# A change to a kernel

A Trainium2 kernel in Tile for eight cores. Each change is traced through the code before it is run; then its result is given, and at the end why.

## The inputs

From the reference program:

~~~python
D_MODEL = 1024
BATCH = 1
SEQ = 1024
DEPTH = 1
CHUNK = 64
EPS = 1e-6
SB_HEADS = 8
SB_HEAD_DIM = 64
SB_WIDTH = SB_HEADS * SB_HEAD_DIM
SB_BLOCK = 128
DN_HEADS = 4
DN_HEAD_DIM = 128
DN_WIDTH = DN_HEADS * DN_HEAD_DIM
CONV_WIDTH = 4
DN_CHUNK = CHUNK
ADA_SCALE = 0.3
IN_SIZES = [SB_WIDTH] * 4 + [DN_WIDTH] * 4 + [DN_HEADS] * 2 + [D_MODEL] * 2
IN_COLS = sum(IN_SIZES)
IN_SPLITS = [int(s) for s in np.cumsum(IN_SIZES)[:-1]]
kernel_name = "hybrid_stickbreak_gated_deltanet_block"
_drawn_inputs = setup_float32
def setup_float32(seed: int = 0) -> dict:
    key = jax.random.key(0)
    ks = jax.random.split(key, 16)
    f32 = jnp.float32
    D = D_MODEL
    nrm = lambda k, shape, s: jax.random.normal(k, shape, f32) * s
    dt = jnp.exp(jax.random.uniform(ks[10], (DEPTH, DN_HEADS), f32, math.log(1e-3), math.log(1e-1)))
    return {
        "x": nrm(ks[0], (BATCH, SEQ, D), 1.0),
        "c": nrm(ks[1], (BATCH, D), 1.0),
        "ada_w": nrm(ks[2], (DEPTH, D, 3 * D), ADA_SCALE * D ** -0.5),
        "ada_b": nrm(ks[3], (DEPTH, 3 * D), 0.02),
        "norm_g": 1.0 + nrm(ks[4], (DEPTH, D), 0.02),
        "w_in": nrm(ks[5], (DEPTH, D, IN_COLS), D ** -0.5),
        "sb_q_g": 1.0 + nrm(ks[6], (DEPTH, SB_HEAD_DIM), 0.02),
        "sb_k_g": 1.0 + nrm(ks[7], (DEPTH, SB_HEAD_DIM), 0.02),
        "conv_w": nrm(ks[8], (DEPTH, CONV_WIDTH, 3 * DN_WIDTH), CONV_WIDTH ** -0.5),
        "dn_a_log": jnp.log(jax.random.uniform(ks[9], (DEPTH, DN_HEADS), f32, 1.0, 16.0)),
        "dn_dt_bias": dt + jnp.log(-jnp.expm1(-dt)),
        "dn_norm_g": 1.0 + nrm(ks[11], (DEPTH, DN_HEAD_DIM), 0.02),
        "w_branch_sb": nrm(ks[12], (DEPTH, SB_WIDTH, D), SB_WIDTH ** -0.5),
        "w_branch_dn": nrm(ks[13], (DEPTH, DN_WIDTH, D), DN_WIDTH ** -0.5),
        "w_out": nrm(ks[14], (DEPTH, D, D), D ** -0.5),
    }
def setup_float32(seed=0):
    import zlib
    import numpy as np
    out = dict(_drawn_inputs(seed))
    spreads = {}
    factors = {'ada_b': 6.337,
     'norm_g': 8.0,
     'sb_q_g': 8.0,
     'sb_k_g': 8.0,
     'dn_a_log': 6.049,
     'dn_dt_bias': 2.745,
     'dn_norm_g': 8.0}
    for name, (base, spread) in spreads.items():
        noise = np.random.default_rng([zlib.crc32(name.encode()), seed]).standard_normal(out[name].shape)
        drawn = base * np.exp(spread * noise) if base else spread * noise
        out[name] = __import__('jax').numpy.asarray(drawn.astype(out[name].dtype))
    for name, factor in factors.items():
        out[name] = (out[name] * factor).astype(out[name].dtype)
    return out
def setup_inputs():
    return {k: jnp.asarray(v).astype(jnp.bfloat16) for k, v in setup_float32(0).items()}
~~~

## The kernel

This version passes the check below. Parts that the changes do not touch are left out, as marked.

~~~python
import random
import numpy as np
import ml_dtypes
import concourse.bass as bass
from concourse import mybir
from concourse.libnrt import PhysicalAddress, get_dma_mask_from_physical, logical_to_physical_core_id
F32 = mybir.dt.float32
BF = mybir.dt.bfloat16
AF = mybir.ActivationFunctionType
OP = mybir.AluOpType
AX = mybir.AxisListType
GROUPS = [list(range(8))]
P = 128
def input_shard_spec():
    ax = ("core_a", "core_b", "hbm")
    return {"ada_w": (None, None, ax), "ada_b": (None, ax)}
class _Plan:
    LAT = 0.25
# ... lines 19 to 31 stand in the diff
        T_ = self.t
        self.succ = {n: [] for n in T_}
        for n, t in T_.items():
            for d in t["deps"]:
                self.succ[d].append(n)
        prio = {}
        def pr(n):
            if n not in prio:
                prio[n] = T_[n]["d"] + max([pr(m) + (self.LAT if T_[m]["e"] != T_[n]["e"] else 0) for m in self.succ[n]], default=0.0)
            return prio[n]
        psum = {k for t in T_.values() for k in t["ps"]}
        for n, t in T_.items():
            pr(n)
        for n, t in T_.items():
            prio[n] += t["b"] + (self.hold if t["e"] != "PE" and any(u in psum for u in t["u"]) else 0.0)
        self.base = prio
    def order(self):
# ... lines 49 to 58 stand in the diff
        u_end = {u: 0.0 for u in self.used}
        bank = [0.0] * 8
        where, order, out, end = {}, {}, [], {}
        free = dict(self.start)
        ready = [n for n in T_ if not todo[n]]
        while ready:
            bt = sorted((f, b) for b, f in enumerate(bank) if f is not None)
            best, cand = None, []
            for n in ready:
                t = T_[n]
                at = max(dep_t[n], free.get(t["e"], 0.0))
                k = len(t["ps"])
                if k:
                    k += t["sp"]
# ... lines 73 to 76 left out
                for tag, _ in t["sl"]:
# ... lines 78 to 90 left out
            a, n = max(((a, n) for a, n in cand if a <= best[0] + 0.12 and T_[n]["e"] == best[1]), key=lambda an: prio[an[1]])
            t = T_[n]
# ... lines 93 to 99 left out
            for tag, key in t["sl"]:
# ... lines 101 to 107 left out
            ready.remove(n)
            for m in self.succ[n]:
                todo[m] -= 1
                dep_t[m] = max(dep_t[m], e + (LAT if T_[m]["e"] != t["e"] else 0.0))
                if not todo[m]:
                    ready.append(m)
            out.append((a, n))
        self.end = end
        return out if len(out) == len(T_) else None
def _consts():
    i = np.arange(P)
    ident = (i[:, None] == i[None, :]).astype(np.float32)
# ... lines 120 to 122 left out
        same = (i[:, None] // (2 * b)) == (i[None, :] // (2 * b))
# ... lines 124 to 134 left out
    bf = np.concatenate([ident, ones, tri_incl.T] + masks + [sbmask, selk, selq, selq], axis=1)
    f = np.concatenate([tri_incl, strict, ones], axis=1)
    return bf.astype(ml_dtypes.bfloat16), f
def kernel(tc, ins, outs):
# ... lines 139 to 148 left out
    NB = cbf.shape[1]
    with tc.sbuf_pool(name="sb", bufs=1) as sb, tc.sbuf_pool(name="wk", bufs=2) as wk, \
            tc.psum_pool(name="ps", bufs=1) as psp:
        banks, psn = [], [0]
# ... lines 153 to 158 stand in the diff
        SP = mybir.EngineType.SP
        PE = mybir.EngineType.PE
        DVE = mybir.EngineType.DVE
        def gather(dst, src, **pat):
# ... lines 163 to 166 left out
        AGP = dict(repeat="R p f -> S p R f")
        A2A = dict(rearrange="R p (S f) -> S p (R f)")
# ... lines 169 to 176 left out
        xt = [T([P, 1024], BF, f"xt{i}") for i in range(4)]
# ... lines 178 to 186 left out
        for i in range(4):
            nc.sync.dma_start(out=xt[i][:], in_=x[bass.ds(half * 512 + 128 * i, 128), :])
# ... lines 189 to 195 left out
        nc.gpsimd.dma_start(out=adt[:, 0:1], in_=ins["dn_a_log"][0:1, bass.ds(head, 1)].broadcast_to([P, 1]))
        nc.gpsimd.dma_start(out=adt[:, 1:2], in_=ins["dn_dt_bias"][0:1, bass.ds(head, 1)].broadcast_to([P, 1]))
# ... lines 198 to 214 left out
        def gated_loads():
            nc.sync.dma_start(out=x8[0:1, 0:4], in_=hall[0:1, 0, 0, 0:4])
# ... lines 217 to 219 left out
        ident = cb[:, 0:P]
        onesb = cb[:, P:2 * P]
        trilb = cb[:, 2 * P:3 * P]
# ... lines 223 to 243 left out
        hall = T([P, 8, 8, P], BF, "hall")
        hw = T([P, 8, P], BF, "hw")
        def sqstat(eng, i):
            junk = wk.tile([P, 1024], BF, name="junk", tag="w", bufs=2)
            if eng == 0:
                nc.scalar.activation(junk[:], xt[i][:], AF.Square, accum_out=ss[:, i:i + 1])
            else:
                nc.vector.tensor_tensor_reduce(out=junk[:], in0=xt[i][:], in1=xt[i][:], scale=1.0, scalar=0.0,
                                               op0=OP.mult, op1=OP.add, accum_out=ss[:, i:i + 1])
        def rstd(lo, hi):
            nc.scalar.activation(rs[:, lo:hi], ss[:, lo:hi], AF.Ln, bias=eps[:], scale=1.0 / 1024)
            nc.scalar.activation(rs[:, lo:hi], rs[:, lo:hi], AF.Exp, scale=-0.5)
        dgr = [T([P, P], BF, f"dgr{i}") for i in range(4)]
        def prange(k):
            tp = ps([P, 512], name="tp")
            for q in range(4):
                nc.tensor.matmul(tp[:, q * P:(q + 1) * P], xt[q][:, k * P:(k + 1) * P], dgr[q][:], start=True, stop=True)
            if k % 2 == 0:
                nc.vector.tensor_scalar(out=hm[:, k, 4:516], in0=tp[:], scalar1=mod[:, 1, k:k + 1], scalar2=mod[:, 0, k:k + 1], op0=OP.mult, op1=OP.add)
            else:
                nc.scalar.activation(hm[:, k, 4:516], tp[:], AF.Identity, scale=mod[:, 1, k:k + 1], bias=mod[:, 0, k:k + 1])
        xhh = T([3, 1024], BF, "xhh")
        gqk = T([64, 1], F32, "gqk")
        gb = T([P, 1024], F32, "gb")
# ... lines 268 to 276 left out
        trl = T([P, 4, P], F32, "trl", tag="Bc")
        E = T([P, 4, P], BF, "E")
        Em = T([P, 4, P], BF, "Em")
        eg = T([P, 512], F32, "eg")
        ec = T([P, 3, 4], F32, "ec")
        pT = [T([P, 516], BF, f"pT{s}") for s in range(3)]
# ... lines 283 to 292 left out
        be = T([P, 4], F32, "be")
        kS = T([64, 1024], BF, "kS")
        qS = T([64, 1024], BF, "qS")
        zS = T([P, 8, 64], BF, "zS")
        rqs = T([P, 8], F32, "rqs")
        vzf = T([P, 8, P], BF, "vzf")
        def bc(a):
            return a.unsqueeze(2).broadcast_to([P, 4, P])
        nc.scalar.preload_act_table_set("natural_log_exp_and_others")
        smp = ps([P, 20], BF)
        nc.tensor.transpose(smp[:, 0:19], sm1[:], ident[0:19, 0:19])
# ... lines 304 to 316 left out
        warm = ps([P, 384], name="warm")
        for k in range(14):
            nc.tensor.matmul(warm[:], ident, xt[0][:, 0:384], start=True, stop=True)
        rstd(0, 4)
        for i in range(4):
            nc.vector.tensor_scalar_mul(dgr[i][:], ident, rs[:, i:i + 1])
# ... lines 323 to 335 left out
        rstd(9, 10)
        nc.vector.tensor_scalar_mul(xhh[:], xh[:], rs[0:3, 9:10])
        smT = T([P, 15], F32, "smT")
        nc.vector.tensor_copy(mod[:, 0, :], mcol[:, 0:8])
# ... lines 340 to 345 stand in the diff
        dg = T([P, 12, P], BF, "dg")
        for s in (1, 0, 2):
            for j in range(4):
                n = 3 * j + s
                nc.gpsimd.tensor_scalar(out=dg[:, n, :], in0=ident, scalar1=smT[:, n:n + 1], scalar2=0.0, op0=OP.mult, op1=OP.add)
        nc.gpsimd.tensor_copy(adf[:], adt[:])
        pps, sgs_, fr = {}, {}, {}
# ... lines 353 to 360 left out
        def f_ba():
            ba = zf[:, :, 128:136]
            nc.vector.tensor_copy(beta[:], ba[:, :, bass.ds(head, 1)].rearrange("p c o -> p (c o)"))
            nc.vector.tensor_copy(av[:], ba[:, :, bass.ds(head + 4, 1)].rearrange("p c o -> p (c o)"))
# ... lines 365 to 376 left out
        def f_ld2():
            nc.vector.tensor_add(t3[:], t3[:], t0[:])
            nc.vector.scalar_tensor_tensor(out=t3[:], in0=av[:], scalar=0.0, in1=t3[:], op0=OP.max, op1=OP.add)
            nc.vector.tensor_scalar(out=ld[:], in0=t3[:], scalar1=ea[:], scalar2=-1.0, op0=OP.mult, op1=OP.mult)
# ... lines 381 to 383 left out
        def f_tph():
            fr["tph"] = ps([P, 8, 4], BF)
            for k in range(8):
                nc.tensor.transpose(fr["tph"][:, k, 0:3], xhh[:, k * P:(k + 1) * P], ident[0:3, 0:3])
        hh = T([P, 8, 3], F32, "hh")
        def f_hh():
            nc.vector.tensor_tensor(out=hh[:], in0=fr["tph"][:, :, 0:3], in1=mod[:, 3, :].unsqueeze(2).broadcast_to([P, 8, 3]), op=OP.mult)
            nc.vector.tensor_tensor(out=hm[:, :, 1:4], in0=hh[:], in1=mod[:, 2, :].unsqueeze(2).broadcast_to([P, 8, 3]), op=OP.add)
        def proj(s, k0):
            if k0 == 0:
# ... lines 394 to 404 stand in the diff
                nc.tensor.matmul(fr["halo", s][:, 0:3], wdn[:, k, s, :], hm[:, k, 1:4], start=(k == 0), stop=(k == 7))
        def hcopy(s):
            nc.vector.tensor_copy(pT[s][:, 1:4], fr["halo", s][:, 0:3])
        def conv(s):
            cp = ps([P, 512])
            for j in range(4):
                nc.tensor.matmul(cp[:], dg[:, 3 * j + s, :], pT[s][:, 1 + j:513 + j], start=(j == 0), stop=(j == 3))
            pps[s] = cp
        def act_t(s):
            sg = wk.tile([P, 512], F32, name="sgc", tag="t512", bufs=3)
            nc.scalar.activation(sg[:], pps[s][:], AF.Tanh, scale=0.5)
            sgs_[s] = sg
        def act_m(s):
            nc.vector.scalar_tensor_tensor(out=cT[s][:], in0=sgs_[s][:], scalar=1.0, in1=pps[s][:], op0=OP.add, op1=OP.mult)
# ... lines 419 to 422 left out
        def f_gps():
            fr["gps"] = ps([P, 4, P], name="gps")
            for c in range(4):
                nc.tensor.matmul(fr["gps"][:, c, :], trl[:, c, :], strf, start=True, stop=True)
        def f_sqk():
            fr["sqk"] = wk.tile([P, 512], BF, name="sqk", tag="b512", bufs=3)
            nc.vector.tensor_tensor(out=fr["sqk"][:], in0=kT[:], in1=kT[:], op=OP.mult)
# ... lines 430 to 449 left out
        def f_m(c):
            nc.vector.scalar_tensor_tensor(out=M[:, c, :], in0=fr["kk"][:, c, :], scalar=bb[:, c:c + 1], in1=E[:, c, :], op0=OP.mult, op1=OP.mult)
        sbs = {}
        hv = hall[:].rearrange("p (h q) k i -> p q k h i", q=2)
        def proj_pieces(q):
            v = {}
            def qk(k0):
                if k0 == 0:
                    v["qk3"] = ps([P, 4, P], name="qk")
                    v["qk"] = v["qk3"][:].rearrange("p h i -> p (h i)")
                for k in range(k0, k0 + 2):
                    nc.tensor.matmul(v["qk3"][:], wsb[:, k, 0:2, :].rearrange("p a c -> p (a c)"), hv[:, q, k], start=(k == 0), stop=(k == 7))
            def sq():
                v["sqs"] = wk.tile([P, 512], BF, name="sqs", tag="b512", bufs=3)
                nc.scalar.activation(v["sqs"][:], v["qk"], AF.Square)
            def kn():
                v["kns"] = ps([64, 512], name="kns")
                nc.tensor.matmul(v["kns"][:], selk, v["sqs"][:], start=True, stop=True)
# ... lines 468 to 475 stand in the diff
                nc.scalar.activation(v["rks"][:], v["kns"][:], AF.Ln, bias=eps[0:64])
                nc.scalar.activation(v["rqt"][:], v["qns"][:], AF.Ln, bias=eps[:])
            def exps():
                nc.scalar.activation(v["rks"][:], v["rks"][:], AF.Exp, scale=-0.5)
                nc.scalar.activation(v["rqt"][:], v["rqt"][:], AF.Exp, scale=-0.5)
            def kfin():
                nc.vector.tensor_scalar_mul(rqs[:, q * 4:q * 4 + 4], v["rqt"][:], -0.125)
                nc.vector.scalar_tensor_tensor(out=kS[:, q * 512:q * 512 + 512], in0=v["qk"][0:64, :], scalar=gqk[:], in1=v["rks"][:], op0=OP.mult, op1=OP.mult)
            def vz(c):
                if c == 0:
# ... lines 486 to 493 stand in the diff
        st = {}
        kpb = [T([P, 1025], F32, f"kp{i}") for i in range(3)]
        for i in range(3):
            nc.gpsimd.memset(kpb[i][:, 1024:1025], 1.0)
        def p_wt(j):
            w = st[j, "w"]
            wtp = ps([P, 8, P], BF, name="wtp")
            for b in range(j + 1):
# ... lines 502 to 510 stand in the diff
            for b in range(j + 1):
                nc.tensor.matmul(ov[:], wT[:, b, :], vzf[:, b, 0:64], start=(b == 0), stop=(b == j))
            st[j, "ov"] = ov
        def p_os(j):
            nc.vector.tensor_mul(osb[:, (j % 4) * 2 + j // 4, :], st[j, "ov"][:], zS[:, j, :])
        dgt = T([P, 8, P], BF, "dgt")
        nc.gpsimd.tensor_tensor(out=dgt[:], in0=ident.unsqueeze(1).broadcast_to([P, 8, P]), in1=mcol[:, 16:24].unsqueeze(2).broadcast_to([P, 8, P]), op=OP.mult)
        def p_gbm(n):
# ... lines 519 to 526 stand in the diff
            mg = sbs["mg", g]
            for k in range(8):
                nc.tensor.matmul(mg[:, c, :], wm[g][:, k, c * P:(c + 1) * P], hw[:, k, :], start=(k == 0), stop=(k == 7))
        wbs = T([P, 4, 1024], BF, "wbs")
        wb2, wo = [None], [None, None]
        def load_wbd():
            wb2[0] = T([P, 4, 1024], BF, "wbd", tag="wdn")
            nc.sync.dma_start(out=wb2[0][:], in_=ins["w_branch_dn"][0].rearrange("(a p) n -> p a n", p=P))
        def load_wo(g):
            wo[g] = T([P, 4, 1024], BF, f"wo{g}", tag="hall" if g else "hm")
# ... lines 537 to 550 stand in the diff
        for c in range(4):
            add(f"zb{c}", "PE", 0.55, lambda c=c: f_zb(c), deps=[f"zb{c - 1}"] if c % 2 else [], uses=[f"zb_{c // 2}"] if c % 2 else [],
                alloc=None if c % 2 else ("Z", f"zb_{c // 2}"))
        for g in range(2):
            add(f"zf{g}", "DVE", 0.38, lambda g=g: f_zf(g), deps=[f"zb{2 * g + 1}"], uses=[f"zb_{g}"])
        add("ba", "DVE", 0.75, f_ba, deps=["zf0", "zf1"])
        add("be_", "ACT", 0.3, f_be, deps=["ba"])
# ... lines 558 to 562 left out
        add("beta", "DVE", 0.2, f_beta, deps=["be_"])
        add("Tth", "ACT", 1.28, lambda: nc.scalar.preload_act_table_set("exp_and_others"), deps=["t3_"])
        add("gqk", "DVE", 0.06, lambda: nc.vector.tensor_mul(gqk[:], smT[0:64, 12:13], smT[0:64, 13:14]))
        for s, rd in ((1, 14.0), (0, 15.5), (2, 17.0)):
# ... lines 567 to 576 stand in the diff
        add("E", "ACT", 0.5, lambda: nc.scalar.activation(E[:], fr["gps"][:], AF.Exp), deps=["gps", "Tth"], uses=["gps"])
        add("sqk", "DVE", 0.33, f_sqk, deps=["m1"], alloc=("b512", "sqk"))
        add("kqn", "PE", 0.12, f_kqn, deps=["sqk"], uses=["sqk"], alloc=("W", "kqn"))
        add("kk", "PE", 4 * U1, f_kk, deps=["m1"], alloc=("A", "kk"))
        add("bb", "DVE", 0.25, f_bb, deps=["kqn", "beta"], uses=["kqn"])
        add("rk", "POOL", 1.0, lambda: nc.gpsimd.tensor_tensor(out=rk[:], in0=rk[:], in1=mhalf[:, 0:4], op=OP.pow), deps=["bb"])
        add("br", "DVE", 0.08, lambda: nc.vector.scalar_tensor_tensor(out=br[:], in0=beta[:], scalar=0.5, in1=rk[:], op0=OP.mult, op1=OP.mult), deps=["rk", "beta"])
# ... lines 584 to 586 left out
        for c in range(4):
            add(f"M{c}", "DVE", 0.26, lambda c=c: f_m(c), deps=["kk", "bb", "E"], uses=["kk"])
        G2 = [P, 2, P]
        idb = ident.unsqueeze(1).broadcast_to(G2)
        Tm, Um, Ys, tl = [None, None], [None, None], [None, None], {}
        B = [T([P, 4, P], BF, f"B{l}") for l in range(7)]
        def b_0(g):
            nc.vector.tensor_tensor(out=B[0][:, 2 * g:2 * g + 2, :], in0=M[:, 2 * g:2 * g + 2, :], in1=msk[0].unsqueeze(1).broadcast_to([P, 2, P]), op=OP.mult)
        def b_l(l):
            nc.gpsimd.tensor_tensor(out=B[l][:], in0=M[:], in1=msk[l].unsqueeze(1).broadcast_to([P, 4, P]), op=OP.mult)
        for g in range(2):
            add(f"B0{g}", "DVE", 0.2, lambda g=g: b_0(g), deps=[f"M{2 * g}", f"M{2 * g + 1}"])
        for l in range(1, 7):
            add(f"B{l}", "POOL", 1.1, lambda l=l: b_l(l), deps=[f"B{l - 1}"] if l > 1 else [f"M{c}" for c in range(4)])
# ... lines 601 to 603 left out
                nc.tensor.matmul(tl[key][:, c, :], lhs(c), rhs(c), start=True, stop=True)
        def u_0(g):
            Um[g] = wk.tile(G2, BF, name="Um", tag=f"Um{g}")
            nc.vector.tensor_tensor(out=Um[g][:], in0=idb, in1=tl["b0", g][:], op=OP.subtract)
# ... lines 608 to 616 stand in the diff
            Um[g] = Un
        def t_a(l, g):
            Tn = wk.tile(G2, BF, name="Tm", tag=f"Tm{g}")
            nc.vector.tensor_tensor(out=Tn[:], in0=Tm[g][:], in1=tl["t", l, g][:], op=OP.add)
            Tm[g] = Tn
        for g in range(2):
            add(f"b0m{g}", "PE", 2 * U1, lambda g=g: mm2(("b0", g), lambda c: B[0][:, 2 * g + c, :], lambda c: ident), deps=[f"B0{g}"], alloc=("A", f"b0{g}"))
            add(f"U0{g}", "DVE", 0.3, lambda g=g: u_0(g), deps=[f"b0m{g}"], uses=[f"b0{g}"])
            add(f"T0{g}", "DVE", 0.2, lambda g=g: t_0(g), deps=[f"B0{g}"])
# ... lines 626 to 632 stand in the diff
                if l < 6:
                    add(f"tm{l}{g}", "PE", 2 * U1, lambda l=l, g=g: mm2(("t", l, g), lambda c: Ys[g][:, c, :], lambda c: Tm[g][:, c, :]),
                        deps=[f"Y{l}{g}", f"T{l - 1}{g}", f"um{l}{g}"], alloc=("A", f"t{l}{g}"))
                    add(f"T{l}{g}", "DVE", 0.34, lambda l=l, g=g: t_a(l, g), deps=[f"tm{l}{g}"], uses=[f"t{l}{g}"])
# ... lines 637 to 641 left out
        def tr4(key, src):
            tl[key] = ps([P, 4, P], BF, name=key)
            for c in range(4):
                nc.tensor.transpose(tl[key][:, c, :], src(c), ident)
        def c4(t_):
            return lambda c: t_[:, c * P:(c + 1) * P]
        def tab(n):
            return lambda: nc.scalar.preload_act_table_set(n)
# ... lines 650 to 656 stand in the diff
        add("sqq", "POOL", 1.1, f_sqq, deps=["m0"], alloc=("b512", "sqq"))
        add("ktm", "PE", 4 * U1, lambda: tr4("ktp", c4(kT)), deps=["m1"], alloc=("A", "ktp"))
        add("kv0", "DVE", 0.6, lambda: nc.vector.tensor_tensor(out=kv[:, :, 0, :], in0=tl["ktp"][:], in1=bc(be[:]), op=OP.mult), deps=["ktm", "be"], uses=["ktp"])
        add("Kt", "DVE", 0.6, lambda: nc.vector.tensor_tensor(out=Kt[:], in0=tl["ktp"][:], in1=bc(ec[:, 1, :]), op=OP.mult), deps=["ktm", "ec"], uses=["ktp"])
# ... lines 661 to 670 stand in the diff
                nc.tensor.matmul(tl["kq"][:, c, :], kT[:, c * P:(c + 1) * P], qT[:, c * P:(c + 1) * P], start=True, stop=True)
        add("kqm", "PE", 4 * U1, f_kq, deps=["m0", "m1"], alloc=("A", "kq"))
        add("inT", "DVE", 0.62, lambda: nc.vector.tensor_tensor(out=inT[:], in0=tl["kq"][:], in1=tl["ETs"][:].rearrange("p (c i) -> p c i", i=P), op=OP.mult),
            deps=["kqm", "ETs"], uses=["kq"])
# ... lines 675 to 677 left out
        add("egm", "PE", 0.95, f_eg, deps=["trl"], alloc=("A", "egp"))
        add("eg", "ACT", 0.53, lambda: nc.scalar.activation(eg[:], tl["eg"][:], AF.Exp), deps=["egm", "Tln"], uses=["egp"])
        add("qe", "POOL", 1.1, lambda: nc.gpsimd.tensor_tensor(out=qe[:], in0=qT[:], in1=eg[:], op=OP.mult), deps=["eg", "m0"])
# ... lines 681 to 684 left out
        add("qnm", "PE", 0.15, f_qn, deps=["sqq"], uses=["sqq"], alloc=("A", "qn"))
        add("rq0", "DVE", 0.08, lambda: nc.vector.tensor_scalar_add(rq[:], tl["qn"][:], 4e-6), deps=["qnm"], uses=["qn"])
        add("rq1", "POOL", 1.0, lambda: nc.gpsimd.tensor_tensor(out=rq[:], in0=rq[:], in1=mhalf[:, 0:4], op=OP.pow), deps=["rq0"])
# ... lines 688 to 694 left out
        WU = T([P, 4, 2, P], BF, "WU", tag="xt2")
        AT = T([P, 4, P], BF, "AT")
        Qh = T([P, 4, P], BF, "Qh")
        def f_wp(g):
            tl["wp", g] = ps([P, 2, 2, P], name="wp")
            for c in range(2):
                nc.tensor.matmul(tl["wp", g][:, c], Um[g][:, c, :], kv[:, 2 * g + c], start=True, stop=True)
        def f_ba(g):
            tl["ba", g] = ps([P, 2, 2, P], name="bap")
            for c in range(2):
                h_ = 2 * g + c
                nc.tensor.matmul(tl["ba", g][:, 1, c, :], Kt[:, h_, :], WU[:, h_, 1, :], start=True, stop=True)
# ... lines 707 to 738 stand in the diff
            nc.tensor.matmul(tl[key][:], a, b, start=True, stop=True)
        def f_sn(c):
            S[c + 1] = T([P, P], BF, f"S{c + 1}")
            nc.vector.tensor_tensor(out=S[c + 1][:], in0=tl["s", c][:], in1=tl["Bc"][:, c, :], op=OP.add)
        for c in range(1, 4):
            add(f"sm{c}", "PE", U1, lambda c=c: f_sp(("s", c), AT[:, c, :], S[c][:]), deps=[f"AT{c // 2}", f"S{c}"], alloc=("A", f"s{c}"))
            add(f"S{c + 1}", "DVE", 0.2, lambda c=c: f_sn(c), deps=[f"sm{c}", f"Bc{c // 2}"], uses=[f"s{c}"])
        add("sall", "CC", 2.2, lambda: gather(sall[:], S[4][:], **AGP), deps=["S4"])
        def f_qp():
            tl["qp"] = ps([P, 4, P], name="qp")
            for c in range(4):
                nc.tensor.matmul(tl["qp"][:, c, :], WU[:, c, 0, :], inT[:, c, :], start=True, stop=True)
        add("qpm", "PE", 4 * U1, f_qp, deps=["WU0", "WU1", "inT"], alloc=("A", "qp"))
# ... lines 752 to 759 left out
        def f_dn(c):
            nc.vector.tensor_tensor(out=D[c + 1][:], in0=tl["d", c][:], in1=tl["Bc"][:, c, :], op=OP.add)
        def f_oc(c):
            if c == 0:
                tl["op"] = ps([P, 4, P], name="op_")
            nc.tensor.matmul(tl["op"][:, c, :], inT[:, c, :], WU[:, c, 1, :], start=True, stop=False)
# ... lines 766 to 769 left out
        def f_og(c):
            nc.vector.scalar_tensor_tensor(out=og[:, bass.ds(half + 2 * c, 1), :].rearrange("p o f -> p (o f)"), in0=tl["op"][:, c, :], scalar=fo[:, c:c + 1], in1=zs[:, c, :], op0=OP.mult, op1=OP.mult)
        for c in range(4):
            if c < 3:
                add(f"dm{c}", "PE", U1, lambda c=c: f_sp(("d", c), AT[:, c, :], D[c][:]), deps=[f"D{c}", f"AT{c // 2}"], alloc=("A", f"d{c}"))
                add(f"D{c + 1}", "DVE", 0.2, lambda c=c: f_dn(c), deps=[f"dm{c}", f"Bc{c // 2}"], uses=[f"d{c}"])
            add(f"ocm{c}", "PE", 2 * U1, lambda c=c: f_oc(c), deps=[f"D{c}", "Qh", "WU1"] + ([f"ocm{c - 1}"] if c else []), uses=["op"] if c else [], alloc=None if c else ("C", "op"))
# ... lines 777 to 781 left out
        add("fo1", "POOL", 1.0, lambda: nc.gpsimd.tensor_tensor(out=fo[:], in0=fo[:], in1=mhalf[:, 0:4], op=OP.pow), deps=["fo0"])
# ... lines 783 to 786 left out
        add("rdn", "CC", 2.0, lambda: gather(rdn[:], og[:].rearrange("p a b -> p (a b)"), **A2A), deps=[f"og{c}" for c in range(4)])
# ... lines 788 to 795 left out
        def f_dt():
            tl["dtp"] = ps([P, 4, P], name="dtp")
            for h in range(4):
                for q in range(2):
                    nc.tensor.matmul(tl["dtp"][:, h, :], rdn[:, (2 * h + q) * P:(2 * h + q + 1) * P], ident, start=(q == 0), stop=(q == 1))
        add("dtm", "PE", 8 * U1, f_dt, deps=["rdn"], alloc=("A", "dtp"))
        add("dT", "DVE", 0.45, lambda: nc.vector.tensor_scalar_mul(dT[:], tl["dtp"][:], smT[:, 14:15]), deps=["dtm"], uses=["dtp"])
        for ct in range(8):
            g, c = ct // 4, ct % 4
            add(f"yd{ct}", "PE", 4 * U1, lambda ct=ct: d_y(ct), deps=["dT"] + ([f"yd{ct - 1}"] if ct else []), uses=[f"ydp{g}"] if c else [], alloc=None if c else ("A", f"ydp{g}"))
            if c == 3:
                add(f"ydT{g}", "DVE", 0.62, lambda g=g: nc.vector.tensor_tensor(out=ydT[:, 4 * g:4 * g + 4, :], in0=tl["yd", g][:], in1=sgm[:, 8 + 4 * g:12 + 4 * g, :], op=OP.mult),
                    deps=[f"yd{ct}", f"sgm{2 + g}"], uses=[f"ydp{g}"])
        for q in range(2):
            p_ = proj_pieces(q)
            for k in range(4):
                add(f"qk{q}{k}", "PE", 8 * U1, lambda p_=p_, k=k: p_["qk"](2 * k), deps=["hall"] + ([f"qk{q}{k - 1}"] if k else []), uses=[f"qk{q}"] if k else [],
                    alloc=None if k else ("Z", f"qk{q}"))
                add(f"vz{q}{k}", "PE", 8 * U1, lambda p_=p_, k=k: p_["vz"](k), deps=["hall"] + ([f"vz{q}{k - 1}"] if k else []), uses=[f"vz{q}"] if k else [],
# ... lines 815 to 825 stand in the diff
        add("wbs", "SP", 0.05, load_wbs, deps=["hall"])
        add("wbd", "SP", 0.05, load_wbd, deps=["wbs"] + lds)
        add("wo0", "SP", 0.05, lambda: load_wo(0), deps=["wbd", "hw", "hh"] + [f"zb{c}" for c in range(4)])
        add("wo1", "SP", 0.1, lambda: load_wo(1), deps=["wo0"] + [f"{a}{q}3" for a in ("qk", "vz") for q in range(2)])
        add("Tsig", "ACT", 1.28, tab("sigmoid_and_others"), deps=["exps0", "exps1", "eg", "ec", "E"])
        def f_sgs():
            tl["sgs"] = wk.tile([P, 8, 64], F32, name="sgs", tag="t512", bufs=3)
            nc.scalar.activation(tl["sgs"][:], vzf[:, :, 64:128], AF.Sigmoid)
        add("sgs", "ACT", 0.5, f_sgs, deps=["Tsig", "vc0", "vc1"], alloc=("t512", "sgs"))
        add("zS", "POOL", 1.1, lambda: nc.gpsimd.tensor_tensor(out=zS[:], in0=vzf[:, :, 64:128], in1=tl["sgs"][:], op=OP.mult), deps=["sgs"], uses=["sgs"])
        kpn = [0]
        def b_z(j, a):
            n = P * (j + 1)
            m = min(512, n - a)
            if a == 0:
                st[j] = kpb[kpn[0] % 3]
                kpn[0] += 1
            z = ps([P, 512], name="z")
            st[j, a] = z
            nc.tensor.matmul(z[:, 0:m], qS[:, j * P:(j + 1) * P], kS[:, a:a + m], start=True, stop=True)
        def b_sg(j, a):
            n = P * (j + 1)
            m = min(512, n - a)
            nc.scalar.activation(st[j][:, 1024 - n + a:1024 - n + a + m], st[j, a][:, 0:m], AF.Sigmoid, scale=rqs[:, j:j + 1])
        def b_scan(j, hi, lo):
            kp = st[j]
            o = 1024 - P * (j + 1)
            nc.vector.tensor_tensor_scan(out=kp[:, o + lo:o + hi][:, ::-1], data0=kp[:, o + lo:o + hi][:, ::-1], data1=sbmask[:, o + lo:o + hi][:, ::-1],
                                         initial=kp[:, o + hi:o + hi + 1], op0=OP.mult, op1=OP.max)
        def b_w(j):
            n = P * (j + 1)
            kp, o = st[j], 1024 - n
            st[j, "w"] = wk.tile([P, 1024], BF, name="w", tag="w")
            nc.gpsimd.tensor_tensor(out=st[j, "w"][:, 0:n], in0=kp[:, o + 1:1025], in1=kp[:, o:1024], op=OP.subtract)
        for j in range(7, -1, -1):
# ... lines 861 to 863 left out
            for a in range(0, n, 512):
                m = min(512, n - a)
                add(f"z{j}{a}", "PE", m / 128 * U1 * 1.4 + 0.05, lambda j=j, a=a: b_z(j, a), deps=kd + ([f"z{j}0"] if a else []), uses=[kp_] if a else [],
                    alloc=("Z", f"z{j}{a}"), alloc2=None if a else ("kp", kp_))
# ... lines 868 to 872 left out
                    deps=([prev] if prev else []) + [f"sg{j}{a}" for a in range(0, n, 512) if a < hi and a + 512 > lo], uses=[kp_])
                prev = f"sc{j}{lo}"
            add(f"w{j}", "POOL", 0.06 + n * 0.0019, lambda j=j: b_w(j), deps=[prev], uses=[kp_], alloc=("w", f"wk{j}"))
            add(f"wt{j}", "PE", (j + 1) * U1 * 1.3, lambda j=j: p_wt(j), deps=[f"w{j}"], uses=[f"wk{j}"], alloc=("W", f"wtp{j}"), alloc2=("wT", f"wTk{j}"))
# ... lines 877 to 890 stand in the diff
                    alloc=None if c else ("C", f"mgp{g}"), spare=2, ready=36.0 + 3.3 * i)
            add(f"sgm{g}", "ACT", 0.5, lambda g=g: nc.scalar.activation(sgm[:, 4 * g:4 * g + 4, :], sbs["mg", g][:], AF.Sigmoid), deps=[f"mg{g}3", "Tsig"], uses=[f"mgp{g}"])
        sT = T([P, 4, P], BF, "sT")
        ysT = T([P, 8, P], BF, "ysT", tag="xt0")
        def s_y(ct):
            g, c = ct // 4, ct % 4
            if c == 0:
                tl["ys", g] = ps([P, 4, P], name="ysp")
# ... lines 899 to 905 stand in the diff
            if c == 3:
                add(f"ysT{g}", "DVE", 0.62, lambda g=g: nc.vector.tensor_tensor(out=ysT[:, 4 * g:4 * g + 4, :], in0=tl["ys", g][:], in1=sgm[:, 4 * g:4 * g + 4, :], op=OP.mult),
                    deps=[f"ys{ct}", f"sgm{g}"], uses=[f"ysp{g}"])
                add(f"yT{g}", "DVE", 0.35, lambda g=g: nc.vector.tensor_tensor(out=ysT[:, 4 * g:4 * g + 4, :], in0=ysT[:, 4 * g:4 * g + 4, :], in1=ydT[:, 4 * g:4 * g + 4, :], op=OP.add),
                    deps=[f"ysT{g}", f"ydT{g}"])
# ... lines 911 to 916 left out
        def f_tmp(n):
            tl["tmp", n] = wk.tile([P, 256], F32, name="tmp", tag="t512", bufs=3)
            nc.vector.tensor_tensor(out=tl["tmp", n][:], in0=tl["fp", n][:], in1=gb[:, 256 * n:256 * n + 256], op=OP.mult)
        for n in range(4):
            for k in (0, 4):
                add(f"fp{n}{k}", "PE", 8 * U1, lambda n=n, k=k: f_fp(n, k), deps=["wo1", f"yT{k // 4}"] + ([f"fp{n}0"] if k else []), uses=[f"fpp{n}"] if k else [],
                    alloc=None if k else ("A", f"fpp{n}"))
            add(f"tmp{n}", "DVE", 0.37, lambda n=n: f_tmp(n), deps=[f"fp{n}4", f"gb{n // 2}"], uses=[f"fpp{n}"], alloc=("t512", f"tmpk{n}"))
            add(f"fin{n}", "DVE", 0.33, lambda n=n: nc.vector.tensor_tensor(out=fin[n][:], in0=tl["tmp", n][:], in1=x8[:, 256 * n:256 * n + 256], op=OP.add),
                deps=[f"tmp{n}"], uses=[f"tmpk{n}"])
# ... lines 927 to 933 stand in the diff
            emit(pl.t[n])
        region.__exit__(None, None, None)
        ov_ = out[0].rearrange("(q h p) d -> p q h d", p=P, q=2)
# ... lines 937 to 954 left out
~~~

## The check

Each version is built for the chip and then run in the instruction-level simulator with its race detector on. The run must end, and the outputs must be finite and agree with the reference within bounds. A version can fail by a data race, a semaphore race, a deadlock, NaN or inf, wrong values, a read of memory that it has not written, or a refusal by the build. The simulator fills memory that was never written with NaN and refuses most reads of bytes that still belong to an earlier tile. Tile gives a tile its slot at its first write; tiles of one tag take their slots in the order in which the code first writes them, while other ready work may be reordered; a deadlock over slots is found when the kernel is built.

## Change 1, to the kernel above

~~~diff
--- before.py
+++ after.py
@@ -19,13 +19,13 @@
     def __init__(self, bufs, start, seeds=(), hold=4.0):
         self.bufs, self.start, self.t, self.used = bufs, start, {}, {}
         self.seeds, self.hold = seeds, hold
-    def add(self, name, eng, dur, fn, deps=(), uses=(), alloc=None, alloc2=None, ready=0.0, bias=0.0, spare=0):
+    def add(self, name, eng, dur, fn, deps=(), uses=(), alloc=None, alloc2=None, ready=0.0, bias=0.0, spare=0, alt=None):
         assert name not in self.t, name
         alloc = [a for a in (alloc, alloc2) if a]
         uses = tuple(uses) + tuple(a[1] for a in alloc)
         ps = [k for tag, k in alloc if tag in "AZWC"]
         sl = [(tag, k) for tag, k in alloc if tag not in "AZWC"]
-        self.t[name] = dict(n=name, e=eng, d=dur, f=fn, deps=tuple(deps), ps=ps, sl=sl, u=uses, r=ready, b=bias, sp=spare)
+        self.t[name] = dict(n=name, e=eng, d=dur, f=fn, deps=tuple(deps), ps=ps, sl=sl, u=uses, r=ready, b=bias, sp=spare, alt=alt, e0=eng, d0=dur)
         for u in uses:
             self.used.setdefault(u, []).append(name)
     def prepare(self):
@@ -49,10 +49,17 @@
         T_, LAT, bufs = self.t, self.LAT, self.bufs
         prio = dict(self.base)
         names = list(T_)
+        alts = [n for n in names if T_[n]["alt"]]
+        flip = {n: False for n in alts}
         for sd in self.seeds:
             rng = random.Random(sd)
             for _ in range(rng.choice((1, 2, 4, 12, 40, 300))):
                 prio[rng.choice(names)] += rng.gauss(0.0, 4.0)
+            if rng.random() < 0.5:
+                n = rng.choice(alts)
+                flip[n] = not flip[n]
+        for n in alts:
+            T_[n]["e"], T_[n]["d"] = T_[n]["alt"] if flip[n] else (T_[n]["e0"], T_[n]["d0"])
         todo = {n: len(t["deps"]) for n, t in T_.items()}
         dep_t = {n: t["r"] for n, t in T_.items()}
         users = {u: len(v) for u, v in self.used.items()}
@@ -153,6 +160,8 @@
         def ps(shape, dt=F32, name="ps"):
             psn[0] += 1
             return psp.tile(shape, dt, tag=f"ps{psn[0]}", name=name, offset=2048 * (banks.pop(0) if banks else psn[0] % 8))
+        def cp(e, out_, in_):
+            (nc.scalar.copy if e == "ACT" else nc.vector.tensor_copy)(out_, in_)
         def T(shape, dt, name, tag=None):
             return sb.tile(shape, dt, name=name, tag=tag or name)
         ACT = mybir.EngineType.Activation
@@ -340,6 +349,9 @@
         nc.vector.scalar_tensor_tensor(out=mod[:, 1, :], in0=mcol[:, 8:16], scalar=1.0, in1=ng, op0=OP.add, op1=OP.mult)
         for k in range(8):
             prange(k)
+        warm2 = ps([P, 384], name="warm2")
+        for k in range(13):
+            nc.tensor.matmul(warm2[:], ident, xt[0][:, 0:384], start=True, stop=True)
         smq = ps([P, 16], BF)
         nc.tensor.transpose(smq[:, 0:15], sm[:], ident[0:15, 0:15])
         nc.vector.tensor_copy(smT[:], smq[:, 0:15])
@@ -394,11 +406,8 @@
                 pps[s] = ps([P, 512])
             for k in range(k0, k0 + 4):
                 nc.tensor.matmul(pps[s][:], wdn[:, k, s, :], hm[:, k, 4:516], start=(k == 0), stop=(k == 7))
-        def pcopy(s):
-            if s == 2:
-                nc.scalar.copy(pT[s][:, 4:516], pps[s][:])
-            else:
-                nc.vector.tensor_copy(pT[s][:, 4:516], pps[s][:])
+        def pcopy(s, e):
+            cp(e, pT[s][:, 4:516], pps[s][:])
         def halo_mm(s):
             fr["halo", s] = ps([P, 4])
             for k in range(8):
@@ -468,8 +477,8 @@
                 v["qns"] = ps([P, 4], name="qns")
                 for c in range(4):
                     nc.tensor.matmul(v["qns"][:, c:c + 1], v["sqs"][:, c * P:(c + 1) * P], selq, start=True, stop=True)
-            def qcopy():
-                nc.scalar.copy(qS[:, q * 512:q * 512 + 512], v["qk"][64:128, :])
+            def qcopy(e):
+                cp(e, qS[:, q * 512:q * 512 + 512], v["qk"][64:128, :])
             def lns():
                 v["rks"] = wk.tile([64, 512], F32, name="rks", tag="t512", bufs=3)
                 v["rqt"] = wk.tile([P, 4], F32, name="rqt")
@@ -486,8 +495,8 @@
                     v["vz"] = ps([P, 4, P], name="vz")
                 for k in range(8):
                     nc.tensor.matmul(v["vz"][:, c, :], hall[:, 2 * c + q, k, :], wsb[:, k, 2:4, :].rearrange("p a c -> p (a c)"), start=(k == 0), stop=(k == 7))
-            def vcopy():
-                nc.scalar.copy(vzf[:, q * 4:q * 4 + 4, :], v["vz"][:])
+            def vcopy(e):
+                cp(e, vzf[:, q * 4:q * 4 + 4, :], v["vz"][:])
             return dict(qk=qk, sq=sq, kn=kn, qcopy=qcopy, lns=lns, exps=exps, kfin=kfin, vz=vz, vcopy=vcopy)
         osb = T([P, 8, 64], BF, "osb")
         sgm = T([P, 16, P], BF, "sgm")
@@ -502,9 +511,9 @@
                 nc.tensor.transpose(wtp[:, b, :], w[:, b * P:(b + 1) * P], ident)
             st[j, "wT"] = wk.tile([P, 8, P], BF, name="wT")
             st[j, "wtp"] = wtp
-        def p_wc(j, a):
-            e = min(a + 4, j + 1)
-            nc.scalar.copy(st[j, "wT"][:, a:e, :], st[j, "wtp"][:, a:e, :])
+        def p_wc(j, a, e):
+            b = min(a + 4, j + 1)
+            cp(e, st[j, "wT"][:, a:b, :], st[j, "wtp"][:, a:b, :])
         def p_ov(j):
             wT = st[j, "wT"]
             ov = ps([P, 64], name="ov")
@@ -519,8 +528,8 @@
             dgf = dgt[:].rearrange("p k i -> p (k i)")
             sbs["gb", n] = ps([P, 512], name="gbp")
             nc.tensor.matmul(sbs["gb", n][:], onesb, dgf[:, 512 * n:512 * n + 512], start=True, stop=True)
-        def p_gbc(n):
-            nc.scalar.copy(gb[:, 512 * n:512 * n + 512], sbs["gb", n][:])
+        def p_gbc(n, e):
+            cp(e, gb[:, 512 * n:512 * n + 512], sbs["gb", n][:])
         def p_mg(g, c):
             if c == 0:
                 sbs["mg", g] = ps([P, 4, P], name="mg")
@@ -537,14 +546,14 @@
             nc.sync.dma_start(out=wo[g][:], in_=ins["w_out"][0][512 * g:512 * g + 512].rearrange("(a p) n -> p a n", p=P))
         U1 = 0.066
         pl = _Plan({"kp": 3, "w": 2, "wT": 2, "t512": 3, "b512": 3},
-                   {"PE": 14.0, "DVE": 14.1, "ACT": 14.1, "POOL": 15.5}, seeds=(975054, 704556, 995440, 888266, 458073, 154008, 623884, 880173, 380954, 654798, 437045, 679285, 749150, 866053, 386625, 712101, 701411, 629259, 380849, 833046, 452351, 77303, 685423, 831925, 586849, 65681, 189048, 979031, 145763, 230827, 776921, 741771, 350630, 243610, 945422, 390907, 208596, 138774, 945754, 957946, 258646, 587585, 870506, 289820, 200355))
+                   {"PE": 14.4, "DVE": 14.5, "ACT": 14.3, "POOL": 18.7}, seeds=(930240, 174175, 940563, 110667, 827398, 288757, 762492, 929116, 477299, 297755, 375941, 460931, 142992, 621024, 10574, 873089, 179088, 129149, 125707, 348234, 183366, 256109, 516783, 584605, 420743, 342225, 612259, 943965, 937309, 703137, 220809, 751534, 601423, 705861, 61180, 121544, 96708, 174411, 950584, 887516, 790921, 744796, 952301, 493331, 95682))
         add = pl.add
         held = {}
         def f_hall():
             gather(hall[:].rearrange("p r k i -> p r (k i)"), hw[:].rearrange("p k i -> p (k i)"), **AGP)
             gated_loads()
         add("hw", "DVE", 0.45, lambda: nc.vector.tensor_copy(hw[:], hm[:, :, bass.ds(head * 128 + 4, 128)]), bias=99)
-        add("hall", "CC", 10.8, f_hall, deps=["hw"])
+        add("hall", "CC", 12.2, f_hall, deps=["hw"])
         add("modh", "DVE", 0.08, lambda: nc.vector.tensor_scalar_mul(mod[:, 2:4, :], mod[:, 0:2, :], halfm[:]))
         add("tph", "PE", 0.25, f_tph, alloc=("W", "tph"))
         add("hh", "DVE", 0.25, f_hh, deps=["tph", "modh"], uses=["tph"])
@@ -567,10 +576,11 @@
             for k in (0, 4):
                 add(f"pj{s}{k}", "PE", 1.04, lambda s=s, k=k: proj(s, k), deps=[f"pj{s}0"] if k else [], uses=[f"pp{s}"] if k else [],
                     alloc=None if k else ("A", f"pp{s}"), ready=rd)
-            add(f"pc{s}", "ACT" if s == 2 else "DVE", 0.52 if s == 2 else 0.65, lambda s=s: pcopy(s), deps=[f"pj{s}4"], uses=[f"pp{s}"])
+            add(f"pc{s}", "ACT" if s == 2 else "DVE", 0.52 if s == 2 else 0.65, lambda e, s=s: pcopy(s, e), deps=[f"pj{s}4"], uses=[f"pp{s}"],
+                alt=("DVE", 0.65) if s == 2 else ("ACT", 0.52))
             add(f"hl{s}", "PE", 0.28, lambda s=s: halo_mm(s), deps=["hh"], alloc=("C", f"halo{s}"), ready=rd)
             add(f"hc{s}", "DVE", 0.07, lambda s=s: hcopy(s), deps=[f"hl{s}"], uses=[f"halo{s}"])
-            add(f"cv{s}", "PE", 1.04, lambda s=s: conv(s), deps=[f"pc{s}", f"hc{s}"], alloc=("A", f"cp{s}"))
+            add(f"cv{s}", "PE", 1.04, lambda s=s: conv(s), deps=[f"pc{s}", f"hc{s}"], alloc=("A", f"cp{s}"), ready={1: 16.3, 0: 17.6, 2: 18.9}[s])
             add(f"t{s}", "ACT", 0.5, lambda s=s: act_t(s), deps=[f"cv{s}", "Tth"], uses=[f"cp{s}"], alloc=("t512", f"sgc{s}"))
             add(f"m{s}", "DVE", 0.62, lambda s=s: act_m(s), deps=[f"t{s}"], uses=[f"cp{s}", f"sgc{s}"])
         add("gps", "PE", 1.05, f_gps, deps=["trl"], alloc=("A", "gps"))
@@ -608,9 +618,12 @@
         def t_0(g):
             Tm[g] = wk.tile(G2, BF, name="Tm", tag=f"Tm{g}")
             nc.vector.tensor_tensor(out=Tm[g][:], in0=idb, in1=B[0][:, 2 * g:2 * g + 2, :], op=OP.subtract)
-        def y_c(l, g):
+        def y_c(l, g, e):
             Ys[g] = wk.tile(G2, BF, name="Y", tag=f"Y{g}")
-            nc.scalar.mul(Ys[g][:], tl["y", l, g][:], -1.0)
+            if e == "ACT":
+                nc.scalar.mul(Ys[g][:], tl["y", l, g][:], -1.0)
+            else:
+                nc.vector.tensor_scalar_mul(Ys[g][:], tl["y", l, g][:], -1.0)
         def u_a(l, g):
             Un = wk.tile(G2, BF, name="Um", tag=f"Um{g}")
             nc.vector.tensor_tensor(out=Un[:], in0=Um[g][:], in1=tl["u", l, g][:], op=OP.add)
@@ -626,7 +639,7 @@
             for l in range(1, 7):
                 add(f"ym{l}{g}", "PE", 2 * U1, lambda l=l, g=g: mm2(("y", l, g), lambda c: B[l][:, 2 * g + c, :], lambda c: Um[g][:, c, :]),
                     deps=[f"U{l - 1}{g}", f"B{l}"], alloc=("A", f"y{l}{g}"))
-                add(f"Y{l}{g}", "ACT", 0.28, lambda l=l, g=g: y_c(l, g), deps=[f"ym{l}{g}"], uses=[f"y{l}{g}"])
+                add(f"Y{l}{g}", "ACT", 0.28, lambda e, l=l, g=g: y_c(l, g, e), deps=[f"ym{l}{g}"], uses=[f"y{l}{g}"], alt=("DVE", 0.33))
                 add(f"um{l}{g}", "PE", 2 * U1, lambda l=l, g=g: mm2(("u", l, g), lambda c: Tm[g][:, c, :], lambda c: Ys[g][:, c, :]),
                     deps=[f"Y{l}{g}", f"T{l - 1}{g}"], alloc=("A", f"u{l}{g}"))
                 last = [f"um{l}{g}"]
@@ -650,7 +663,7 @@
         add("Tln", "ACT", 1.28, tab("natural_log_exp_and_others"), deps=["t0", "t1", "t2", "sgz"])
         add("be", "DVE", 0.08, lambda: nc.vector.scalar_tensor_tensor(out=be[:], in0=ec[:, 0, :], scalar=-1.0, in1=bb[:], op0=OP.mult, op1=OP.mult), deps=["ec", "bb"])
         add("zs2", "DVE", 0.6, lambda: nc.vector.scalar_tensor_tensor(out=zs[:], in0=fr["sgz"][:], scalar=1.0, in1=zf[:, :, 0:128], op0=OP.add, op1=OP.mult), deps=["sgz"], uses=["sgz"])
-        add("Em", "DVE", 0.35, lambda: nc.vector.tensor_tensor(out=Em[:], in0=E[:], in1=trilb.unsqueeze(1).broadcast_to([P, 4, P]), op=OP.mult), deps=["E"])
+        add("Em", "DVE", 0.35, lambda e: (nc.vector if e == "DVE" else nc.gpsimd).tensor_tensor(out=Em[:], in0=E[:], in1=trilb.unsqueeze(1).broadcast_to([P, 4, P]), op=OP.mult), deps=["E"], alt=("POOL", 1.15))
         def f_sqq():
             tl["sqq"] = wk.tile([P, 512], BF, name="sqq", tag="b512", bufs=3)
             nc.gpsimd.tensor_tensor(out=tl["sqq"][:], in0=qT[:], in1=qT[:], op=OP.mult)
@@ -661,10 +674,10 @@
         add("vtm", "PE", 4 * U1, lambda: tr4("vtp", c4(vT)), deps=["m2"], alloc=("A", "vtp"))
         add("kv1", "DVE", 0.6, lambda: nc.vector.tensor_tensor(out=kv[:, :, 1, :], in0=tl["vtp"][:], in1=bc(br[:]), op=OP.mult), deps=["vtm", "br"], uses=["vtp"])
         add("etm", "PE", 4 * U1, lambda: tr4("etp", lambda c: Em[:, c, :]), deps=["Em"], alloc=("A", "etp"))
-        def f_ets():
+        def f_ets(e):
             tl["ETs"] = T([P, 512], BF, "ETs", tag="B0")
-            nc.scalar.copy(tl["ETs"][:].rearrange("p (c i) -> p c i", i=P), tl["etp"][:])
-        add("ETs", "ACT", 0.5, f_ets, deps=["etm", "b0m0", "b0m1", "T00", "T01", "B1"], uses=["etp"])
+            cp(e, tl["ETs"][:].rearrange("p (c i) -> p c i", i=P), tl["etp"][:])
+        add("ETs", "ACT", 0.5, f_ets, deps=["etm", "b0m0", "b0m1", "T00", "T01", "B1"], uses=["etp"], alt=("DVE", 0.42))
         def f_kq():
             tl["kq"] = ps([P, 4, P], name="kq")
             for c in range(4):
@@ -707,32 +720,29 @@
                 nc.tensor.matmul(tl["ba", g][:, 0, c, :], WU[:, h_, 0, :], Kt[:, h_, :], start=True, stop=False)
                 nc.tensor.matmul(tl["ba", g][:, 0, c, :], ident, dgl[:, h_, :], start=False, stop=True)
         S = [None] * 5
-        def f_s1():
+        def f_s1(e):
             S[1] = T([P, P], BF, "S1")
-            nc.scalar.copy(S[1][:], tl["ba", 0][:, 1, 0, :])
+            cp(e, S[1][:], tl["ba", 0][:, 1, 0, :])
         dgl = T([P, 4, P], BF, "dgl")
         add("dgl", "POOL", 1.1, lambda: nc.gpsimd.tensor_tensor(out=dgl[:], in0=ident.unsqueeze(1).broadcast_to([P, 4, P]), in1=bc(ec[:, 2, :]), op=OP.mult), deps=["ec"])
-        def f_at(g):
-            if g == 0:
-                nc.vector.tensor_copy(AT[:, 0:2, :], tl["ba", 0][:, 0])
-            else:
-                nc.scalar.copy(AT[:, 2:4, :], tl["ba", 1][:, 0])
-        def f_bc(g):
+        def f_at(g, e):
+            cp(e, AT[:, 2 * g:2 * g + 2, :], tl["ba", g][:, 0])
+        def f_bc(g, e):
             if g == 0:
                 tl["Bc"] = T([P, 4, P], F32, "Bc")
-            nc.scalar.copy(tl["Bc"][:, 2 * g:2 * g + 2, :], tl["ba", g][:, 1])
+            cp(e, tl["Bc"][:, 2 * g:2 * g + 2, :], tl["ba", g][:, 1])
         for g in range(2):
             add(f"wpm{g}", "PE", 4 * U1, lambda g=g: f_wp(g), deps=[f"U6{g}", "kv0", "kv1"], alloc=("A", f"wp{g}"))
             if g == 0:
-                add("WU0", "ACT", 0.5, lambda: nc.scalar.copy(WU[:, 0:2], tl["wp", 0][:]), deps=["wpm0"], uses=["wp0"])
+                add("WU0", "ACT", 0.5, lambda e: cp(e, WU[:, 0:2], tl["wp", 0][:]), deps=["wpm0"], uses=["wp0"], alt=("DVE", 0.6))
             else:
-                add("WU1", "DVE", 0.6, lambda: nc.vector.tensor_copy(WU[:, 2:4], tl["wp", 1][:]), deps=["wpm1"], uses=["wp1"])
+                add("WU1", "DVE", 0.6, lambda e: cp(e, WU[:, 2:4], tl["wp", 1][:]), deps=["wpm1"], uses=["wp1"], alt=("ACT", 0.5))
             add(f"bam{g}", "PE", 6 * U1, lambda g=g: f_ba(g), deps=[f"WU{g}", "Kt", "dgl"], alloc=("A", f"ba{g}"))
-        add("S1", "ACT", 0.25, f_s1, deps=["bam0"], uses=["ba0"])
+        add("S1", "ACT", 0.25, f_s1, deps=["bam0"], uses=["ba0"], alt=("DVE", 0.2))
         for g in range(2):
-            add(f"AT{g}", "ACT" if g else "DVE", 0.33, lambda g=g: f_at(g), deps=[f"bam{g}"], uses=[f"ba{g}"])
-        add("Bc0", "ACT", 0.4, lambda: f_bc(0), deps=["bam0", "egm", "gps", "S1"], uses=["ba0"])
-        add("Bc1", "ACT", 0.4, lambda: f_bc(1), deps=["bam1", "Bc0"], uses=["ba1"])
+            add(f"AT{g}", "ACT" if g else "DVE", 0.33, lambda e, g=g: f_at(g, e), deps=[f"bam{g}"], uses=[f"ba{g}"], alt=("DVE" if g else "ACT", 0.33))
+        add("Bc0", "ACT", 0.4, lambda e: f_bc(0, e), deps=["bam0", "egm", "gps"], uses=["ba0"], alt=("DVE", 0.35))
+        add("Bc1", "ACT", 0.4, lambda e: f_bc(1, e), deps=["bam1", "Bc0"], uses=["ba1"], alt=("DVE", 0.35))
         sall = T([P, 8, P], BF, "sall")
         def f_sp(key, a, b):
             tl[key] = ps([P, P], name="sp")
@@ -815,11 +825,11 @@
                     alloc=None if k else ("C", f"vz{q}"), spare=2)
             add(f"sq{q}", "ACT", 0.55, p_["sq"], deps=[f"qk{q}3"], uses=[f"qk{q}"], alloc=("b512", f"sqs{q}"))
             add(f"kn{q}", "PE", 0.45, p_["kn"], deps=[f"sq{q}"], uses=[f"sqs{q}"], alloc=("A", f"kns{q}"), alloc2=("W", f"qns{q}"))
-            add(f"qc{q}", "ACT", 0.5, p_["qcopy"], deps=[f"qk{q}3"], uses=[f"qk{q}"])
+            add(f"qc{q}", "ACT", 0.5, p_["qcopy"], deps=[f"qk{q}3"], uses=[f"qk{q}"], alt=("DVE", 0.6))
             add(f"lns{q}", "ACT", 0.7, p_["lns"], deps=[f"kn{q}", "Tln"], uses=[f"kns{q}", f"qns{q}"], alloc=("t512", f"rks{q}"))
             add(f"exps{q}", "ACT", 0.65, p_["exps"], deps=[f"lns{q}"], uses=[f"rks{q}"])
             add(f"kf{q}", "DVE", 0.75, p_["kfin"], deps=[f"exps{q}", "gqk"], uses=[f"qk{q}", f"rks{q}"])
-            add(f"vc{q}", "ACT", 0.5, p_["vcopy"], deps=[f"vz{q}3"], uses=[f"vz{q}"])
+            add(f"vc{q}", "ACT", 0.5, p_["vcopy"], deps=[f"vz{q}3"], uses=[f"vz{q}"], alt=("DVE", 0.62))
         def load_wbs():
             nc.sync.dma_start(out=wbs[:], in_=ins["w_branch_sb"][0].rearrange("(a p) n -> p a n", p=P))
         lds = [f"pj{s}4" for s in range(3)] + [f"hl{s}" for s in range(3)]
@@ -877,14 +887,15 @@
             ws = []
             for a in range(0, j + 1, 4):
                 ws.append(f"wc{j}{a}")
-                add(ws[-1], "ACT", 0.1 + min(4, j + 1 - a) * 0.09, lambda j=j, a=a: p_wc(j, a), deps=[f"wt{j}"], uses=[f"wtp{j}", f"wTk{j}"])
+                add(ws[-1], "ACT", 0.1 + min(4, j + 1 - a) * 0.09, lambda e, j=j, a=a: p_wc(j, a, e), deps=[f"wt{j}"], uses=[f"wtp{j}", f"wTk{j}"],
+                    alt=("DVE", 0.08 + min(4, j + 1 - a) * 0.1))
             add(f"ov{j}", "PE", (j + 1) * U1, lambda j=j: p_ov(j), deps=ws + ["vc0", "vc1"], uses=[f"wTk{j}"], alloc=("A", f"ov{j}"))
             add(f"os{j}", "DVE", 0.16, lambda j=j: p_os(j), deps=[f"ov{j}", "zS"], uses=[f"ov{j}"])
         rsb = T([P, 512], BF, "rsb")
         add("rsb", "CC", 2.0, lambda: gather(rsb[:], osb[:].rearrange("p a b -> p (a b)"), **A2A), deps=[f"os{j}" for j in range(8)])
         for g in range(2):
             add(f"gbm{g}", "PE", 4 * U1, lambda g=g: p_gbm(g), alloc=("C", f"gbp{g}"), spare=2)
-            add(f"gb{g}", "ACT", 0.5, lambda g=g: p_gbc(g), deps=[f"gbm{g}"], uses=[f"gbp{g}"])
+            add(f"gb{g}", "ACT", 0.5, lambda e, g=g: p_gbc(g, e), deps=[f"gbm{g}"], uses=[f"gbp{g}"], alt=("DVE", 0.6))
         for i, g in enumerate((2, 3, 0, 1)):
             for c in range(4):
                 add(f"mg{g}{c}", "PE", 8 * U1, lambda g=g, c=c: p_mg(g, c), deps=[f"mg{g}{c - 1}"] if c else [], uses=[f"mgp{g}"] if c else [],
@@ -899,7 +910,7 @@
             for a in range(4):
                 nc.tensor.matmul(tl["ys", g][:, c, :], wbs[:, a, ct * P:(ct + 1) * P], sT[:, a, :], start=(a == 0), stop=(a == 3))
         add("stm", "PE", 4 * U1, lambda: tr4("stp", lambda a: rsb[:, P * a:P * a + P]), deps=["rsb"], alloc=("A", "stp"))
-        add("sT", "ACT", 0.45, lambda: nc.scalar.copy(sT[:], tl["stp"][:]), deps=["stm"], uses=["stp"])
+        add("sT", "ACT", 0.45, lambda e: cp(e, sT[:], tl["stp"][:]), deps=["stm"], uses=["stp"], alt=("DVE", 0.42))
         for ct in range(8):
             g, c = ct // 4, ct % 4
             add(f"ys{ct}", "PE", 4 * U1, lambda ct=ct: s_y(ct), deps=["sT"] + ([f"ys{ct - 1}"] if ct else []), uses=[f"ysp{g}"] if c else [], alloc=None if c else ("A", f"ysp{g}"))
@@ -927,7 +938,7 @@
             add(f"st{n}", "OUT", 1.6, lambda: None, deps=[f"fin{n}"] + ([f"st{n - 1}"] if n else []))
         def emit(t):
             banks[:] = t["banks"]
-            t["f"]()
+            t["f"](t["e"]) if t["alt"] else t["f"]()
             assert not banks, t["n"]
         pl.prepare()
         for a, n in pl.order():
~~~

### Trace

1. Hunks in order.
   - `_Plan.add`: new `alt`, plus stored `e0`, `d0`.
   - `order`: per-seed flip of a task's engine.
   - `cp(e, out_, in_)` helper.
   - `warm2`: 13 matmuls into a new [128,384] fp32 PSUM tile before `smq`.
   - `pcopy`, `qcopy`, `vcopy`, `p_wc`, `p_gbc` now take an engine (`pT`, `qS`, `vzf`, `wT`, `gb`).
   - New start times and seeds; `hall` 10.8 to 12.2.
   - `pc`, `cv` entries; `y_c` (tags Y0, Y1).
   - `Em` on DVE or POOL.
   - `f_ets` (tag B0), `f_s1`, `f_at`, `f_bc` (tag Bc), `WU0/1`.
   - `Bc0` loses its dependency `S1`.
   - `qc`, `vc`, `wc`, `gb`, `sT` entries; `emit` passes the engine.

2. Does every callback get the right argument count? `t["f"](t["e"]) if t["alt"] else t["f"]()`. The entries with `alt` are pc, Y, Em, ETs, WU0, WU1, S1, AT, Bc0, Bc1, qc, vc, wc, gb and sT. Their functions take `e` first: `lambda e, s=s: pcopy(s, e)`, `lambda e, l=l, g=g`, bare `f_ets(e)`, `f_s1(e)`, `p_["qcopy"]` as `qcopy(e)`, `p_["vcopy"]` as `vcopy(e)`. Conversely, no entry without `alt` has a function that requires `e`. The counts match.

3. Is the name `cp` captured wrongly? `conv` has `cp = ps([P, 512])`, and that binding is local to `conv`, which never calls the helper. In `p_wc` the old local `e` was the end index. It is now `b`, and both slices use `a:b`. For j=7: a=0 gives 0:4 and a=4 gives 4:8. For j=4: a=4 gives 4:5. For j=0: 0:1. `p_ov` reads blocks 0 to j, all covered, and it waits on every name in `ws`.

4. Flip timing. `flip` starts all False, seeds toggle it, then `T_[n]["e"], T_[n]["d"]` are set once, before `todo` and the loop that reads `t["e"]`. The engine used by the plan is therefore the engine emitted. `prepare` ran earlier with the default engines, which affects only priorities. `pr` raises no issue because `alt` never changes `deps`. With 45 seeds and about half of them toggling, some copies really do move. Which ones cannot be formed by hand, so every alternative must be safe.

5. Legality of alternatives. DVE from PSUM to bf16 SBUF with one PSUM input: legal for pT, vzf, wT, AT, WU, S1, ETs, sT; gb and Bc are fp32. ACT copy from PSUM is what the other direction uses. `nc.vector.tensor_scalar_mul(..., -1.0)` equals `nc.scalar.mul`. `Em` on POOL: `E` and `trilb` are both SBUF, as is `Em`, so the ban on PSUM operands for GpSimd (the Trainium skill, PSUM page) is not touched. `qcopy` on DVE reads PSUM partitions 64 to 127 and writes 0 to 63; one input, both starts on quadrant edges, so the two-SBUF-input hang condition does not arise.

6. Can two engines now meet on one PSUM bank? `wtp` is [128,8,128] bf16, 2048 bytes, one bank; `wc70` may be on ACT and `wc74` on DVE. The Trainium skill's PSUM page says that simultaneous reads by two engines in one bank and quadrant raise a collision, read against read included. These are accesses to one tile, though, and Tile serializes a same-bank pair of engines within a tensor. `ba0` read by AT0, S1 and Bc0 on mixed engines is the same situation, as is `qk` read by `sq`, `qc` and `kf`. Each closes on that tracker, at a cost in time only.

7. Removed dependency: `Bc0` was `["bam0", "egm", "gps", "S1"]`. What did S1 guard? S1 depends only on `bam0`, which Bc0 still names. `tl["Bc"]` takes tag "Bc" from `trl`; the printed reader `f_gps` and the task `egm` are still listed, so the release of `trl` precedes the first write of Bc. S1 itself writes tile "S1" and reads `ba0`; `uses=["ba0"]` on both keeps the bank until both end. `sm1` still waits on `AT0` and `S1`, and `S2` on `Bc0`. `Bc1` waits on `Bc0`, so `tl["Bc"]` exists when it is sliced. No needed order is lost.

8. `warm2`. `ps` is called with `banks` empty, so the bank is `psn % 8` and `smq` moves one bank on. The eight `prange` tiles take eight consecutive banks, so `warm2` takes the bank of tile k=0 and `smq` that of k=1. Both earlier tiles are read by hm writes that stand earlier in the code, so the slots are released without a cycle. Size 384 × 4 = 1536 bytes, below 2048. Inputs: `ident` and `xt[0][:, 0:384]`, loaded and already used by `warm`. `warm2` is never read; `start=True` on each makes the values immaterial. `xt[0]` gives its bytes to `ysT` (tag xt0) much later, and that write must wait for these reads.

9. Slots over rotating tags. `wT` has two slots: the plan allocates at `wt{j}` and frees after `ov{j}`, and deps put `wt`, `wc`, `ov` in order. Either `wc` half may write first, but both belong to one tile. For Y, Y{l+2} follows U{l+1}, um{l+1}, T{l} and tm{l}, so the two-slot reuse is preceded by all readers of Y{l}. Python state `Ys[g]` is more delicate: could Y{l+1} be emitted before tm{l}, which reads `Ys[g]` when emitted? um{l} leads to U{l}, ym{l+1}, Y{l+1}, while tm{l} is ready as soon as um{l} ends. The deps of U{l} stand in left-out lines. The shown chain alone does not forbid it, though PE would have to leave tm idle for about a microsecond. The diff neither adds nor removes an edge here, but new seeds and Y on DVE alter the plan.

10. ETs on DVE: tag B0 replaces `B[0]`; deps `b0m0, b0m1, T00, T01` name all printed readers of B0. The reader `inT` waits on `ETs`. `AT` halves: `2 * g:2 * g + 2` gives 0:2 and 2:4, equal to the old slices. `pT` columns 4:516 are unchanged, with the halo in 1:4; `conv` reads 1+j to 513+j, up to 515 at j=3, inside what is written.

11. Could `order()` return None, making the loop fail? That needs the plan to stall on slots. The seeds and start times are replaced together with the algorithm, which fits a searched plan, and `bufs` is unchanged. The bank-choice lines are left out, so no stall can be shown.

12. Weighing: no certain fault is found. The riskiest new accesses are the two-engine reads of one PSUM bank in `wc`, closed by Tile's same-tensor serialization, and `Bc0` without S1, closed by the remaining `bam0`, `egm`, `gps`. The residue is a plan order that exposes `Ys[g]` (wrong values) or a slot cycle. The forecast is a pass.

Verdict before the run: it passes the check (chance of passing: 83 in 100).

### Result

The version passed the check.

## Why change 1 passed

A near version deadlocked:

~~~text
concourse.bass_interp.DeadlockException: Deadlock detected!
Tile tp_335 (needed by I-336, InstMatmult from kernel.py::269) is waiting for a slot of tag 'ps10' of pool 'ps' (bufs=1); live tiles on the bytes of that tag's free slots: warm_227.
If tiles on the same bytes must be live at the same time, give one of them other bytes, for example with offset= or a larger ring window.
Core 0, ins I-337, InstMatmult from kernel.py::269 deadlocked waiting for instruction I-336, InstMatmult from kernel.py::269 to start in instruction I-337
Core 0, ins I-338, InstMatmult from kernel.py::269 deadlocked waiting for instruction I-336, InstMatmult from kernel.py::269 to start in instruction I-338
[cut]
~~~

From that version to this one:

~~~diff
--- before.py
+++ after.py
@@ -350,6 +350,7 @@
         for k in range(8):
             prange(k)
+        warm2 = ps([P, 384], name="warm2")
         for k in range(13):
-            nc.tensor.matmul(warm[:], ident, xt[0][:, 0:384], start=True, stop=True)
+            nc.tensor.matmul(warm2[:], ident, xt[0][:, 0:384], start=True, stop=True)
         smq = ps([P, 16], BF)
         nc.tensor.transpose(smq[:, 0:15], sm[:], ident[0:15, 0:15])
~~~

The place most likely to break is the new run of 13 matmuls after `prange`. `ps` gives each tile its own tag at `offset=2048 * (... psn[0] % 8)`, so the eight `prange` tiles cover all eight banks, the bank of `warm` among them.

In the near version those 13 matmuls still wrote `warm`, whose last access then stood after `prange`. The message shows the result: `tp_335` (tag `ps10`, 10 % 8 = 2) waits for a slot on bytes held by live `warm_227`. The release of `warm` needs the 13 matmuls, which the code traces behind the `tp` matmuls, also on PE. I-337 and I-338 wait on I-336. The part of the message that would close the circle is cut, but the two versions differ only in the tile that the 13 matmuls write, so it is their use of `warm` that keeps the slot from `tp_335`. Which k is `tp_335` cannot be told, since lines between `warm` and `prange` are left out.

`warm2 = ps([P, 384], name="warm2")` removes this. `warm` now ends with its 14 matmuls before `rstd(0, 4)`. `warm2` is the ninth tile from `prange(0)`, so it shares that first tile's bank, whose reader, the `hm` write, already stands earlier. `smq` follows on the bank of k=1.

The message gives the first half of the rule: tiles on the same bytes cannot be live together. The second half is how Tile releases a tile: a slot is free only after every access to its earlier tile.

On a chip. No chip run of this version is shown, and a pass in the simulator leaves that open.

The trace in hindsight. Step 8 decided it: it placed `warm2` on the bank of k=0 and `smq` on that of k=1, and found both earlier tiles read before in the code. The near run confirms that such a placement matters. Step 8 did not ask what reusing `warm` would have done, and step 12 named other accesses as riskiest.

The recounts agree: 1536 bytes for `warm2`, 2048 for `wtp`, 45 seeds, columns up to 515.

Steps 9 and 11 rested on left-out lines (the deps of U, the bank choice). The pass settles for this build that the plan completes and that the order chosen gives right values. It does not show which alternatives were flipped; engines not chosen were not run.

To carry over. When matmuls are added to an existing PSUM tile in a `tc.manual_schedule` region that orders PE, list the tiles that PE first writes since on the same bank: if one stands between the tile's old last access and the new one, the later tile waits for a release that lies behind it. A fresh tile avoids this if its bank's earlier tile has its last access before and its own last access stands before the next tile on that bank.
